# Finer-grained start-up of the first weight units, and a reworked matmul sequence for the three-pass products

A Trainium2 kernel in raw Bass, reviewed for correctness before it was run.

## The reference

~~~python
import math
import jax
import jax.numpy as jnp
from jax import lax
import numpy as np
D_MODEL = 2048
BATCH = 1
SEQ = 256
DEPTH = 1
RET_QK_DIM = 128
RET_V_DIM = 256
RET_HEADS = D_MODEL // RET_V_DIM
RET_QK_WIDTH = RET_HEADS * RET_QK_DIM
RET_WIDTH = RET_HEADS * RET_V_DIM
CHUNK = 128
DIFF_HEAD_DIM = 128
DIFF_V_DIM = 2 * DIFF_HEAD_DIM
DIFF_HEADS = D_MODEL // DIFF_V_DIM
DIFF_QK_WIDTH = DIFF_HEADS * 2 * DIFF_HEAD_DIM
DIFF_WIDTH = DIFF_HEADS * DIFF_V_DIM
Q_BLOCK = 128
ROPE_THETA = 10000.0
NORM_EPS = 1e-6
SUBLN_EPS = 1e-5
SPLIT_SIZES = (RET_QK_WIDTH, RET_QK_WIDTH, RET_WIDTH, RET_WIDTH,
               DIFF_QK_WIDTH, DIFF_QK_WIDTH, DIFF_WIDTH, DIFF_WIDTH,
               D_MODEL, D_MODEL)
SPLIT_POINTS = tuple(int(v) for v in np.cumsum(SPLIT_SIZES)[:-1])
IN_WIDTH = int(sum(SPLIT_SIZES))
kernel_name = 'hybrid_retention_diffattn_gated_block'
def rmsnorm(x, w, eps):
    xf = x.astype(jnp.float32)
    y = xf * lax.rsqrt(jnp.mean(xf * xf, axis=-1, keepdims=True) + eps)
    if w is not None:
        y = y * w.astype(jnp.float32)
    return y.astype(x.dtype)
def rotary_tables(pos, inv_freq, dtype):
    ang = pos[:, None] * inv_freq[None, :]
    emb = jnp.concatenate([ang, ang], axis=-1)
    return jnp.cos(emb).astype(dtype)[:, None, :], jnp.sin(emb).astype(dtype)[:, None, :]
def rotate_half(x):
    x1, x2 = jnp.split(x, 2, axis=-1)
    return jnp.concatenate([-x2, x1], axis=-1)
def apply_rotary(x, cos, sin):
    return x * cos + rotate_half(x) * sin
def retention(q, k, v):
    b, s, h, dk = q.shape
    dv = v.shape[-1]
    n = s // CHUNK
    log_gamma = jnp.log1p(-jnp.exp2(-5.0 - jnp.arange(h, dtype=jnp.float32)))
    qc = q.reshape(b, n, CHUNK, h, dk)
    kc = k.reshape(b, n, CHUNK, h, dk)
    vc = v.reshape(b, n, CHUNK, h, dv)
    idx = jnp.arange(CHUNK, dtype=jnp.float32)
    rel = idx[:, None] - idx[None, :]
    decay_mask = jnp.where(rel >= 0.0,
                           jnp.exp(log_gamma[:, None, None] * jnp.maximum(rel, 0.0)[None]),
                           0.0)
    scores = jnp.einsum('bnqhd,bnkhd->bnhqk', qc, kc) * decay_mask
    o_intra = jnp.einsum('bnhqk,bnkhe->bnqhe', scores, vc)
    zeta = jnp.exp(log_gamma[None, :] * (CHUNK - 1.0 - idx)[:, None])
    kv = jnp.einsum('bnkhd,bnkhe->bnhde', kc, vc * zeta[:, :, None])
    chunk_decay = jnp.exp(log_gamma * CHUNK)[:, None, None]
    def step(state, kv_i):
        return state * chunk_decay + kv_i, state
    init = jnp.zeros((b, h, dk, dv), kv.dtype)
    _, prev = lax.scan(step, init, jnp.moveaxis(kv, 1, 0))
    prev = jnp.moveaxis(prev, 0, 1)
    xi = jnp.exp(log_gamma[None, :] * (idx + 1.0)[:, None])
    o_cross = jnp.einsum('bnqhd,bnhde->bnqhe', qc, prev) * xi[:, :, None]
    return (o_intra + o_cross).reshape(b, s, h, dv)
def diff_attention(q, k, v, lam):
    b, s, h, _, d = q.shape
    n = s // Q_BLOCK
    qb = (q * (d ** -0.5)).reshape(b, n, Q_BLOCK, h, 2, d)
    qb = jnp.moveaxis(qb, 1, 0)
    key_pos = jnp.arange(s)
    def block(args):
        q_blk, i = args
        q_pos = i * Q_BLOCK + jnp.arange(Q_BLOCK)
        scores = jnp.einsum('bqhcd,bkhcd->bhcqk', q_blk, k).astype(jnp.float32)
        causal = key_pos[None, :] <= q_pos[:, None]
        scores = jnp.where(causal, scores, -jnp.inf)
        probs = jax.nn.softmax(scores, axis=-1)
        attn = probs[:, :, 0] - lam * probs[:, :, 1]
        return jnp.einsum('bhqk,bkhe->bqhe', attn.astype(v.dtype), v)
    out = lax.map(block, (qb, jnp.arange(n)))
    return jnp.moveaxis(out, 0, 1).reshape(b, s, h, 2 * d)
def setup_inputs(seed: int = 0) -> dict:
    key = jax.random.key(seed)
    ks = jax.random.split(key, 12)
    f32 = jnp.float32
    x = jax.random.normal(ks[0], (BATCH, SEQ, D_MODEL), f32)
    norm_w = 1.0 + 0.02 * jax.random.normal(ks[1], (DEPTH, D_MODEL), f32)
    w_in = jax.random.normal(ks[2], (DEPTH, D_MODEL, IN_WIDTH), f32) * D_MODEL ** -0.5
    w_ret_up = jax.random.normal(ks[3], (DEPTH, RET_WIDTH, D_MODEL), f32) * RET_WIDTH ** -0.5
    w_diff_up = jax.random.normal(ks[4], (DEPTH, DIFF_WIDTH, D_MODEL), f32) * DIFF_WIDTH ** -0.5
    w_out = jax.random.normal(ks[5], (DEPTH, D_MODEL, D_MODEL), f32) * D_MODEL ** -0.5
    lambda_q1 = 0.1 * jax.random.normal(ks[6], (DEPTH, DIFF_HEAD_DIM), f32)
    lambda_k1 = 0.1 * jax.random.normal(ks[7], (DEPTH, DIFF_HEAD_DIM), f32)
    lambda_q2 = 0.1 * jax.random.normal(ks[8], (DEPTH, DIFF_HEAD_DIM), f32)
    lambda_k2 = 0.1 * jax.random.normal(ks[9], (DEPTH, DIFF_HEAD_DIM), f32)
    subln_w = 1.0 + 0.02 * jax.random.normal(ks[10], (DEPTH, DIFF_V_DIM), f32)
    final_norm_w = 1.0 + 0.02 * jax.random.normal(ks[11], (D_MODEL,), f32)
    return {'x': x, 'norm_w': norm_w, 'w_in': w_in, 'w_ret_up': w_ret_up,
            'w_diff_up': w_diff_up, 'w_out': w_out, 'lambda_q1': lambda_q1,
            'lambda_k1': lambda_k1, 'lambda_q2': lambda_q2, 'lambda_k2': lambda_k2,
            'subln_w': subln_w, 'final_norm_w': final_norm_w}
def reference(x, norm_w, w_in, w_ret_up, w_diff_up, w_out, lambda_q1, lambda_k1,
              lambda_q2, lambda_k2, subln_w, final_norm_w):
    b, s, _ = x.shape
    pos = jnp.arange(s, dtype=jnp.float32)
    ret_inv_freq = jnp.exp(-math.log(10000.0) * jnp.linspace(0.0, 1.0, RET_QK_DIM // 2, dtype=jnp.float32))
    rope_inv_freq = ROPE_THETA ** (-jnp.arange(0, DIFF_HEAD_DIM, 2, dtype=jnp.float32) / DIFF_HEAD_DIM)
    ret_cos, ret_sin = rotary_tables(pos, ret_inv_freq, x.dtype)
    rope_cos, rope_sin = rotary_tables(pos, rope_inv_freq, x.dtype)
    h = x
    for l in range(DEPTH):
        xn = rmsnorm(h, norm_w[l], NORM_EPS)
        proj = xn @ w_in[l]
        (rq, rk, rv, rz, dq, dk, dv, dz, g_ret, g_diff) = jnp.split(proj, SPLIT_POINTS, axis=-1)
        rq = apply_rotary(rq.reshape(b, s, RET_HEADS, RET_QK_DIM), ret_cos, ret_sin)
        rk = apply_rotary(rk.reshape(b, s, RET_HEADS, RET_QK_DIM) * (RET_QK_DIM ** -0.5), ret_cos, ret_sin)
        rv = rv.reshape(b, s, RET_HEADS, RET_V_DIM)
        o_ret = retention(rq, rk, rv).astype(h.dtype)
        o_ret = rmsnorm(o_ret, None, NORM_EPS).reshape(b, s, RET_WIDTH)
        o_ret = o_ret * jax.nn.silu(rz)
        dq = apply_rotary(dq.reshape(b, s, 2 * DIFF_HEADS, DIFF_HEAD_DIM), rope_cos, rope_sin)
        dk = apply_rotary(dk.reshape(b, s, 2 * DIFF_HEADS, DIFF_HEAD_DIM), rope_cos, rope_sin)
        dq = dq.reshape(b, s, DIFF_HEADS, 2, DIFF_HEAD_DIM)
        dk = dk.reshape(b, s, DIFF_HEADS, 2, DIFF_HEAD_DIM)
        dv = dv.reshape(b, s, DIFF_HEADS, DIFF_V_DIM)
        lam_init = 0.8 - 0.6 * math.exp(-0.3 * l)
        lam = (jnp.exp(jnp.sum(lambda_q1[l].astype(jnp.float32) * lambda_k1[l].astype(jnp.float32)))
               - jnp.exp(jnp.sum(lambda_q2[l].astype(jnp.float32) * lambda_k2[l].astype(jnp.float32)))
               + lam_init)
        o_diff = diff_attention(dq, dk, dv, lam).astype(h.dtype)
        o_diff = rmsnorm(o_diff, subln_w[l], SUBLN_EPS) * (1.0 - lam_init)
        o_diff = o_diff.reshape(b, s, DIFF_WIDTH) * jax.nn.silu(dz)
        mixed = (jax.nn.sigmoid(g_ret) * (o_ret @ w_ret_up[l])
                 + jax.nn.sigmoid(g_diff) * (o_diff @ w_diff_up[l]))
        h = h + mixed @ w_out[l]
    return rmsnorm(h, final_norm_w, NORM_EPS)
_drawn_inputs = setup_inputs
def setup_inputs(seed=0):
    import zlib
    import numpy as np
    out = dict(_drawn_inputs(seed))
    spreads = {}
    factors = {'norm_w': 3.48,
     'lambda_q1': 30.988,
     'lambda_q2': 4.15,
     'lambda_k2': 5.648,
     'subln_w': 22.432,
     'final_norm_w': 8.457,
     'lambda_k1': 2.671}
    for name, (base, spread) in spreads.items():
        noise = np.random.default_rng([zlib.crc32(name.encode()), seed]).standard_normal(out[name].shape)
        drawn = base * np.exp(spread * noise) if base else spread * noise
        out[name] = jnp.asarray(drawn.astype(out[name].dtype))
    for name, factor in factors.items():
        out[name] = (out[name] * factor).astype(out[name].dtype)
    return out
~~~

## The kernel before

This version passed the check below.

Parts that the change does not touch are left out, as marked.

~~~python
from contextlib import ExitStack
import numpy as np
import concourse.bass as bass
from concourse import mybir
P = 128
F32 = mybir.dt.float32
F32R = mybir.dt.float32r
ALU = mybir.AluOpType
ACT = mybir.ActivationFunctionType
AX_X = mybir.AxisListType.X
TOKENS, D = 256, 2048
BLOCKS = TOKENS // P
KT = D // P
COLS = 512
KU = 2
UNITS = KT // KU
RING = 4
AHEAD = 3
GROUPS_D = D // COLS
HALF = COLS // 2
QK = 128
V = 256
HEADS = D // V
QT = COLS // QK
RQ, RK, RV, RZ = 0, 1024, 2048, 4096
DQ, DK, DV, DZ = 6144, 8192, 10240, 12288
G_RET, G_DIFF = 14336, 16384
LAM_INIT = 0.2
NORM_EPS, SUBLN_EPS = 1e-6, 1e-5
MOST_NEGATIVE = -3.4028234663852886e38
RET_ITS, RET_G = 2, 8
UP_ITS, UP_G = 2, 2
DIFF_ITS, DIFF_G = 4, 5
U_RET = 0
U_UP = U_RET + RET_ITS * RET_G * UNITS
U_DIFF = U_UP + UP_ITS * UP_G * UNITS
U_TAIL = U_DIFF + DIFF_ITS * DIFF_G * UNITS
U_OUT = U_TAIL + GROUPS_D * UNITS
U_END = U_OUT + GROUPS_D * UNITS
X_HALVES = 2
X_NORM_STEPS = 3
FIRST = UNITS - AHEAD
HALVED = 3
ROTATE_Q, ROTATE_K = (13, 10), (17, 16)
SQUARE = 32
STRIPS = P // SQUARE
TURN = 16 * STRIPS
WARM_UPS = 7
TURN_LAG = AHEAD + RING + 1
def first_order():
    for g in range(3):
        yield g, 0
    for u in range(1, UNITS // 2):
        for g in range(2):
            yield g, u
    for g in range(2):
        for u in range(UNITS // 2, UNITS):
            yield g, u
    for u in range(1, UNITS):
        yield 2, u
ORDER = tuple(first_order())
X_PAIR_AT = {ORDER.index((0, j)): j for j in range(UNITS)}
def unit_at(n):
    return ORDER[n] if n < len(ORDER) else (n // UNITS, n % UNITS)
def weight_groups():
    for it in range(RET_ITS):
        for first, step in ((RQ, COLS), (RK, COLS), (RZ, 2 * COLS), (RZ + COLS, 2 * COLS), (RV, 2 * COLS),
                            (RV + COLS, 2 * COLS), (G_RET, 2 * COLS), (G_RET + COLS, 2 * COLS)):
            yield "in", it * step + first
    for j in range(GROUPS_D):
        yield "ret_up", j * COLS
    for it in range(DIFF_ITS):
        for first in (DQ, DK, DZ, DV, G_DIFF):
            yield "in", it * COLS + first
    for name in ("diff_up", "out"):
        for j in range(GROUPS_D):
# ... lines 77 to 97 left out
def build(nc, x, x_t, norm_w, w_in, w_ret_up, w_diff_up, w_out, lambda_q1, lambda_k1, lambda_q2,
# ... lines 99 to 102 left out
    with ExitStack() as ctx:
        def sb(name, shape, dt=F32):
            return ctx.enter_context(nc.sbuf_tensor(name, shape, dt))
        def sem(name):
            return ctx.enter_context(nc.semaphore(name))
# ... lines 108 to 156 left out
        bank = [ctx.enter_context(nc.psum_tensor(f"bank{b}", [P, COLS], F32)) for b in range(8)]
# ... lines 158 to 225 left out
        def keys_hi(a):
            return ot_hi[:, KT - QT:KT, :].rearrange("p k t -> p (k t)")[:, a * 3 * P:(a + 1) * 3 * P]
        def keys_lo(a):
            return ot_lo[:, KT - QT:KT, :].rearrange("p k t -> p (k t)")[:, a * 3 * P:(a + 1) * 3 * P]
        def attn_strips(a):
            return attn_t(a).rearrange("p (i x r) -> p x i r", i=STRIPS, x=3)
# ... lines 232 to 240 left out
        def by_strips(t):
            return t.rearrange("p k (s r) -> p k s r", r=SQUARE)
        left_hi, left_lo = ot_hi[:, KT - QT:KT, :], ot_lo[:, KT - QT:KT, :]
        def rows_of(t, b):
            return t[:, :, b * P:(b + 1) * P].rearrange("p m (i r) -> p m i r", r=SQUARE)
        def by_heads(strips):
            return strips.rearrange("p (i m r) -> p m i r", m=QT, r=SQUARE)
        def right_strips(b):
            return zs[:, b, COLS:2 * COLS]
        def right_whole(b, m):
            return right_strips(b).rearrange("p (i m r) -> p m i r", m=QT, r=SQUARE)[:, m, :, :]
        def left_strips(b):
            return normed[:, b, :, :, :].rearrange("p e b t -> p (e b t)")
        def load_x_t(eng, j, pairs):
            ks = slice(KU * j, KU * (j + pairs))
            eng.dma_start(xt_raw[:, ks, :], x_t[:, ks, :]).then_inc(xt_landed[j], 16)
        def load_rope(eng, kinds, landed):
            eng.dma_start(rope_sb[:, kinds, :, :], rope[kinds].rearrange("s (b p) c -> p s b c", p=P)) \
               .then_inc(landed, 16)
        block = ctx.enter_context(nc.Block())
        @block.sync
        def _(sp):
            def load_unit(w, n, u, col):
                s = n % RING
                sp.wait_ge(units_split, 2 * (n + 1))
                if n == 0:
                    sp.dma_start(xt_raw[:, 0, :], x_t[:, 0, :]).then_inc(first_x_landed, 16)
                    sp.dma_start(raw[:, s, 0, :], w[:, 0, col:col + COLS]).then_inc(half_landed[0], 16)
                    sp.dma_start(xt_raw[:, 1:KU, :], x_t[:, 1:KU, :]).then_inc(xt_landed[0], 16)
                    sp.dma_start(raw[:, s, 1:KU, :], w[:, 1:KU, col:col + COLS]).then_inc(raw_landed[s], 16)
                elif n < HALVED:
                    sp.dma_start(raw[:, s, 0, :], w[:, 0, col:col + COLS]).then_inc(half_landed[n], 16)
                    sp.dma_start(raw[:, s, 1:KU, :], w[:, 1:KU, col:col + COLS]).then_inc(raw_landed[s], 16)
                else:
                    sp.dma_start(raw[:, s, :, :], w[:, u * KU:(u + 1) * KU, col:col + COLS]) \
                      .then_inc(raw_landed[s], 16)
            def turn(slot, event, dst, size):
                sp.wait_ge(squares_ready[slot], event + 1)
                for i in range(STRIPS):
                    rows = slice(i * SQUARE, (i + 1) * SQUARE)
                    sp.dma_start(dst[:, i, :], squares_t[rows, slot, 0:STRIPS * size].rearrange("c (j e) -> c j e", j=STRIPS)) \
                      .then_inc(turned[slot], 16)
            def turn_right(b, event):
                turn(b, event, right_strips(b).rearrange("p (i e) -> p i e", i=STRIPS), P)
            def turn_left(b, event):
                turn(b, event, left_strips(b).rearrange("p (i e) -> p i e", i=STRIPS), P)
            def turn_head(m, event, head):
                if head >= 2:
                    sp.wait_ge(ot_lo_ready, head - 1)
                turn(m % 2, event, rot[:, m % 2, :].rearrange("p (i e) -> p i e", i=STRIPS), P)
            def turn_attn(a, event):
                turn(a, event, attn_t(a).rearrange("p (i e) -> p i e", i=STRIPS), 3 * SQUARE)
            def turn_mixed(j, b):
                if j:
                    sp.wait_ge(mt_lo_ready, 2 * j)
                turn(b, tail_turns(j), rot[:, b, :].rearrange("p (i e) -> p i e", i=STRIPS), P)
            groups = tuple(weight_groups())
            for turn_of in range(len(groups)):
                for n in range(turn_of * UNITS, (turn_of + 1) * UNITS):
                    g, u = unit_at(n)
                    name, col = groups[g]
                    behind = n - TURN_LAG
                    if U_RET <= behind < U_UP:
# ... lines 304 to 321 left out
                    if U_TAIL <= behind < U_OUT + UNITS:
                        j, u_behind = (behind - U_TAIL) // UNITS - 1, (behind - U_TAIL) % UNITS
                        if j >= 0 and u_behind == 1:
                            for b in range(BLOCKS):
                                turn_mixed(j, b)
# ... lines 327 to 331 left out
                    if n in (11, 12):
                        b = n - 11
                        sp.dma_start(gate[:, b, :], x[b * P:(b + 1) * P, :]).then_inc(x_landed, 16)
                    if n == 13:
                        load_rope(sp, slice(0, 1), rope_landed[0])
                    if n == 33:
                        load_rope(sp, slice(1, 3), rope_landed[1])
                    if n == 19:
                        sp.wait_ge(x_squared, BLOCKS)
                        sp.dma_start(decay_sb, decay).then_inc(decay_landed, 16)
                    if n == 34:
                        sp.dma_start(sub08[:, :], subln_w.broadcast_to([P, V])).then_inc(tables_landed, 16)
                        sp.dma_start(causal_sb[:], causal).then_inc(tables_landed, 16)
                    if n == 35:
                        for i, row in enumerate((lambda_q1, lambda_k1, lambda_q2, lambda_k2)):
                            sp.dma_start(lam_row(i), row.broadcast_to([P, P])).then_inc(lambda_landed, 16)
            for b in range(BLOCKS):
                for i in range(GROUPS_D // 2):
                    for y_ready in (y_even, y_odd):
                        c = {y_even: (0, 3), y_odd: (1, 2)}[y_ready][i]
                        sp.wait_ge(y_ready, b * (GROUPS_D // 2) + i + 1)
                        cols = slice(c * COLS, (c + 1) * COLS)
                        sp.dma_start(out[b * P:(b + 1) * P, cols], mixed[:, b, cols]).then_inc(stored, 16)
            sp.wait_ge(stored, 16 * BLOCKS * GROUPS_D)
        @block.gpsimd
        def _(pool):
# ... lines 358 to 409 left out
        def _(act):
# ... lines 411 to 413 left out
            def split_hi(n, u):
                s = u % RING
                act.wait_ge(units_done, n + 1)
                act.wait_ge(raw_landed[s], (n - s) * 4 + 16)
                act.activation(w_hi[:, s, :, :], raw[:, s, :, :], ACT.Copy).then_inc(hi_ready, 1)
            def group_done(n_last):
                act.wait_ge(units_done, n_last + (RING + 1))
            def sigmoid_z(n_last, banks, half):
                group_done(n_last)
# ... lines 423 to 432 left out
            def read_keys_hi(a, src, dst):
                act.activation(dst, src, ACT.Copy).then_inc(keys_hi_ready, 1)
            def sigmoid_gate(n_last, banks, dst, col):
                group_done(n_last)
                for b in range(BLOCKS):
                    act.activation(dst[:, b, col:col + COLS], bank[banks + b][:, :], ACT.Sigmoid,
                                   scale=x_rstd[:, b:b + 1]) \
                       .then_inc(drained[banks + b], 1)
            def squares(m, fills):
                act.wait_ge(filled[6 + m % 2], fills + 1)
                for b in range(BLOCKS):
                    last = act.activation(junk[:, m % 2, b * V:(b + 1) * V], bank[6 + m % 2][:, b * V:(b + 1) * V], ACT.Square,
                                          scale=V ** -0.5, accum_out=ss[:, m % 2, b:b + 1])
                last.then_inc(squares_done, 1)
            def round_strips(dst, strips, b, event, ready):
                act.wait_ge(turned[b], TURN * (event + 1))
# ... lines 449 to 452 left out
            def read_ot_hi(m, head, event):
                act.wait_ge(turned[m % 2], TURN * (event + 1))
                act.activation(ot_hi[:, head * 2:head * 2 + 2, :].rearrange("p k (b i r) -> p (k b) i r", b=BLOCKS, i=STRIPS),
                               head_t(m), ACT.Copy) \
                   .then_inc(ot_hi_ready, 1)
            def xt_hi_tile(k):
                act.activation(xt_hi[:, k, :], xt_raw[:, k, :], ACT.Copy, scale=norm_col[:, k:k + 1]) \
                   .then_inc(xt_hi_ready, 1)
            def square_x(b):
                act.wait_ge(x_landed, 16 * (b + 1))
                for h in range(X_HALVES):
                    part = gate[:, b, h * (D // X_HALVES):(h + 1) * (D // X_HALVES)]
                    last = act.activation(part, part, ACT.Square, accum_out=x_part[:, h, b:b + 1])
                last.then_inc(x_squared, 1)
            act.wait_ge(norm_w_landed, 16)
            act.wait_ge(first_x_landed, 16)
            xt_hi_tile(0)
            act.wait_ge(half_landed[0], 16)
            act.activation(w_hi[:, 0, 0, :], raw[:, 0, 0, :], ACT.Copy).then_inc(half_hi_ready, 1)
            act.wait_ge(xt_landed[0], 16)
            for k in range(1, KU):
                xt_hi_tile(k)
            act.wait_ge(raw_landed[0], 16)
            act.activation(w_hi[:, 0, 1:KU, :], raw[:, 0, 1:KU, :], ACT.Copy).then_inc(hi_ready, 1)
            def xt_hi_pair(j):
                act.wait_ge(xt_landed[xt_chunk(j)], 16)
                for k in range(KU * j, KU * (j + 1)):
                    xt_hi_tile(k)
            for n in range(1, HALVED):
                act.wait_ge(half_landed[n], 16)
                act.activation(w_hi[:, n, 0, :], raw[:, n, 0, :], ACT.Copy).then_inc(half_hi_ready, 1)
                act.wait_ge(raw_landed[n], 16)
                act.activation(w_hi[:, n, 1:KU, :], raw[:, n, 1:KU, :], ACT.Copy).then_inc(hi_ready, 1)
            for n in range(HALVED, UNITS):
                if n in X_PAIR_AT:
                    xt_hi_pair(X_PAIR_AT[n])
                split_hi(n, n)
            for it in range(RET_ITS):
                n0 = it * (RET_G * UNITS) + U_RET
                for s in range(FIRST, FIRST + RET_G * UNITS):
                    if s == RET_G * UNITS:
                        sigmoid_gate(n0 + 63, 2, mixed, it * (2 * COLS) + COLS)
                    if n0 + (s + AHEAD) in X_PAIR_AT:
                        xt_hi_pair(X_PAIR_AT[n0 + (s + AHEAD)])
                    split_hi(n0 + (s + AHEAD), (s + AHEAD) % UNITS)
                    if it == 0 and s in (10, 11):
                        square_x(s - 10)
                    if s in (ROTATE_Q[it] + 4, ROTATE_Q[it] + 5):
                        b = s - (ROTATE_Q[it] + 4)
                        round_strips(right_hi, right_strips(b), b, ret_turns(it, 0), right_hi_ready)
                    if s in (ROTATE_K[it] + 4, ROTATE_K[it] + 5):
                        b = s - (ROTATE_K[it] + 4)
                        round_strips(left_hi, left_strips(b), b, ret_turns(it, 1), left_hi_ready)
                    if s == 22:
                        copy_left(1)
                    if s == 24:
                        act.wait_ge(x_norm_step, X_NORM_STEPS)
                        sigmoid_z(n0 + 23, 0 if it else 4, 0)
                    if s == 32:
                        sigmoid_z(n0 + 31, 2, 1)
# ... lines 513 to 538 left out
            for it in range(DIFF_ITS):
                n0 = it * (DIFF_G * UNITS) + U_DIFF
                for s in range(FIRST, FIRST + DIFF_G * UNITS):
# ... lines 542 to 553 left out
                    if s in (24, 26):
                        a = (s - 24) // 2
                        act.wait_ge(neg_max_ready, it * 2 + (a + 1))
                        for j, (c0, c1) in enumerate(((0, 256), (256, 512), (512, 640), (640, 768))):
                            p = probs[:, a * 6 * P + c0:a * 6 * P + c1]
                            last = act.activation(p, p, ACT.Exp, bias=neg_max[:, a, j:j + 1],
                                                  accum_out=row_sum[:, a, j:j + 1])
                        last.then_inc(exp_done, 1)
                    if s == 27:
                        sigmoid_z(n0 + 23, 0, 0)
# ... lines 564 to 608 left out
        def _(dve):
# ... lines 610 to 612 left out
            def split_lo(n, u):
                s = u % RING
                dve.wait_ge(hi_ready, n + 1)
                dve.tensor_tensor(w_lo[:, s, :, :], raw[:, s, :, :], w_hi[:, s, :, :].bitcast(F32), ALU.subtract) \
                   .then_inc(units_split, 2)
            def group_done(n_last):
                dve.wait_ge(units_done, n_last + (RING + 1))
            def turn_squares(slot, event, src, size, mixed_up, words_apart):
                if event:
# ... lines 622 to 648 left out
            def read_v_lo(count, banks, half):
                for b in range(BLOCKS):
                    cols = slice(half * COLS, (half + 1) * COLS)
                    dve.wait_ge(v_hi_ready, count + (b + 1))
                    dve.scalar_tensor_tensor(out=v_lo[:, b, cols], in0=bank[banks + b][:, :], scalar=x_rstd[:, b:b + 1],
                                             in1=v_hi[:, b, cols].bitcast(F32), op0=ALU.mult, op1=ALU.subtract) \
                       .then_inc(drained[banks + b], 1)
            def read_keys_lo(count, src, hi, dst):
                dve.wait_ge(keys_hi_ready, count + 1)
                dve.tensor_tensor(dst, src, hi.bitcast(F32), ALU.subtract).then_inc(keys_lo_ready, 1)
            def strips_rest(dst, hi, strips, b, hi_ready, count, ready):
                dve.wait_ge(hi_ready, count + 1)
                dve.tensor_tensor(rows_of(dst, b), by_heads(strips), rows_of(hi, b).bitcast(F32), ALU.subtract) \
                   .then_inc(ready, 1)
            def gate_z(count, banks, half, freed):
                for b in range(BLOCKS):
                    z = zs[:, b, half * COLS:(half + 1) * COLS]
                    dve.wait_ge(z_sigmoid, count + (b + 1))
                    dve.scalar_tensor_tensor(out=z, in0=z, scalar=x_rstd[:, b:b + 1], in1=bank[banks + b][:, :],
                                             op0=ALU.mult, op1=ALU.mult).then_inc(drained[freed + b], 1)
            def norm_head(m, head, zcol, uses, event):
                src = bank[6 + m % 2]
                dve.wait_ge(rstd_ready, head + 1)
                for b in range(BLOCKS):
                    last = dve.scalar_tensor_tensor(
                        out=normed[:, m % 2, :, b, :], in0=src[:, b * V:(b + 1) * V].rearrange("p (e t) -> p e t", t=P),
                        scalar=rstd[:, m % 2, b:b + 1], in1=zs[:, b, zcol:zcol + V].rearrange("p (e t) -> p e t", t=P),
                        op0=ALU.mult, op1=ALU.mult)
                last.then_inc(drained[6 + m % 2], 1)
                dve.wait_ge(drained[6 + m % 2], uses + 1)
                turn_squares(m % 2, event, normed[:, m % 2, :, :, :].rearrange("p e b t -> p (e b t)"), P, True, False)
            def read_ot_lo(m, head, count):
                dve.wait_ge(ot_hi_ready, count + 1)
                lo = ot_lo[:, head * 2:head * 2 + 2, :].rearrange("p k (b i r) -> p (k b) i r", b=BLOCKS, i=STRIPS)
                hi = ot_hi[:, head * 2:head * 2 + 2, :].rearrange("p k (b i r) -> p (k b) i r", b=BLOCKS, i=STRIPS)
                dve.tensor_tensor(lo, head_t(m), hi.bitcast(F32), ALU.subtract) \
                   .then_inc(ot_lo_ready, 1)
            def xt_lo_tile(k):
                dve.wait_ge(xt_hi_ready, k + 1)
                dve.scalar_tensor_tensor(out=xt_lo[:, k, :], in0=xt_raw[:, k, :], scalar=norm_col[:, k:k + 1],
                                         in1=xt_hi[:, k, :].bitcast(F32), op0=ALU.mult, op1=ALU.subtract) \
                   .then_inc(xt_lo_ready, 1)
            xt_lo_tile(0)
            dve.wait_ge(half_hi_ready, 1)
            dve.tensor_tensor(w_lo[:, 0, 0, :], raw[:, 0, 0, :], w_hi[:, 0, 0, :].bitcast(F32), ALU.subtract) \
               .then_inc(units_split, 1)
            for k in range(1, KU):
                xt_lo_tile(k)
            dve.wait_ge(hi_ready, 1)
            dve.tensor_tensor(w_lo[:, 0, 1:KU, :], raw[:, 0, 1:KU, :], w_hi[:, 0, 1:KU, :].bitcast(F32), ALU.subtract) \
               .then_inc(units_split, 1)
            for n in range(1, HALVED):
                dve.wait_ge(half_hi_ready, n + 1)
                dve.tensor_tensor(w_lo[:, n, 0, :], raw[:, n, 0, :], w_hi[:, n, 0, :].bitcast(F32), ALU.subtract) \
                   .then_inc(units_split, 1)
                dve.wait_ge(hi_ready, n + 1)
                dve.tensor_tensor(w_lo[:, n, 1:KU, :], raw[:, n, 1:KU, :], w_hi[:, n, 1:KU, :].bitcast(F32), ALU.subtract) \
                   .then_inc(units_split, 1)
            for n in range(HALVED, UNITS):
                if n in X_PAIR_AT:
                    for k in range(KU * X_PAIR_AT[n], KU * (X_PAIR_AT[n] + 1)):
                        xt_lo_tile(k)
                split_lo(n, n)
            for it in range(RET_ITS):
                n0 = it * (RET_G * UNITS) + U_RET
                q0, k0 = ROTATE_Q[it], ROTATE_K[it]
                for s in range(FIRST, FIRST + RET_G * UNITS):
                    if n0 + (s + AHEAD) in X_PAIR_AT:
                        for k in range(KU * X_PAIR_AT[n0 + (s + AHEAD)], KU * (X_PAIR_AT[n0 + (s + AHEAD)] + 1)):
                            xt_lo_tile(k)
                    split_lo(n0 + (s + AHEAD), (s + AHEAD) % UNITS)
                    if s == q0:
                        dve.wait_ge(rope_ready, BLOCKS)
                    if s in (q0, q0 + 1):
                        group_done(n0 + q0 - 1 if it == 0 else n0 + 7)
                        rotate(0, it * 4 + (s - q0), 0, ret_uses(it, 0), s - q0, ret_turns(it, 0))
                    if s in (ROTATE_Q[it] + 4, ROTATE_Q[it] + 5):
                        b = s - (ROTATE_Q[it] + 4)
                        strips_rest(right_lo, right_hi, right_strips(b), b, right_hi_ready, it * 2 + b, right_lo_ready)
                    if s in (ROTATE_K[it] + 4, ROTATE_K[it] + 5):
                        b = s - (ROTATE_K[it] + 4)
                        strips_rest(left_lo, left_hi, left_strips(b), b, left_hi_ready, it * 2 + b, left_lo_ready)
                    if s in (k0, k0 + 1):
                        group_done(n0 + k0 - 1)
                        rotate(0, it * 4 + (2 + s - k0), 2, ret_uses(it, 0), s - k0, ret_turns(it, 1))
                    for m in {25: (0, 1), 28: (2, 3)}.get(s, ()):
                        if m == 0:
                            dve.wait_ge(decay_landed, 16)
                        src = bank[6 + m % 2]
                        dve.wait_ge(filled[6 + m % 2], ret_uses(it, m // 2) + 1)
                        head = decay_sb[:, it * 4 + m, :]
# ... lines 740 to 742 left out
                    if s == 26:
                        gate_z(it * 4, 0 if it else 4, 0, 0)
                    if s == 33:
                        gate_z(it * 4 + 2, 2, 1, 2)
# ... lines 747 to 764 left out
            for i in range(2):
                last = dve.tensor_tensor_reduce(out=lam_row(4 + i), in0=lam_row(2 * i), in1=lam_row(2 * i + 1), scale=1.0,
                                                scalar=0.0, op0=ALU.mult, op1=ALU.add, accum_out=lam_dot[:, i:i + 1])
            last.then_inc(lam_step, 1)
            dve.wait_ge(tables_landed, 16 * 2)
            dve.tensor_scalar(sub08[:, :], sub08[:, :], 1.0 - LAM_INIT, None, ALU.mult).then_inc(sub_ready, 1)
            def merge_ret(n_last, banks, col):
                group_done(n_last)
                for b in range(BLOCKS):
                    part = mixed[:, b, col:col + COLS]
                    dve.tensor_tensor(part, part, bank[banks + b][:, :], ALU.mult).then_inc(drained[banks + b], 1)
            for it in range(UP_ITS):
                n0 = it * (UP_G * UNITS) + U_UP
# ... lines 778 to 786 left out
            for it in range(DIFF_ITS):
                n0 = it * (DIFF_G * UNITS) + U_DIFF
                for s in range(FIRST, FIRST + DIFF_G * UNITS):
# ... lines 790 to 807 left out
                    if s in (23, 25):
                        a = (s - 23) // 2
                        for src, keys, c0, j0 in ((6, 2 * P, 0, 0), (7, P, 4 * P, 2)):
                            dve.wait_ge(filled[src], diff_fills_67(it, a) + 1)
                            dve.sem_inc(scores_seen, 1)
                            for c in range(2):
                                p0 = a * 6 * P + c0 + c * keys
                                last = dve.tensor_tensor_reduce(
                                    out=probs[:, p0:p0 + keys], in0=bank[src][:, c * keys:(c + 1) * keys],
                                    in1=causal_sb[:, 2 * P - keys:2 * P], scale=1.0, scalar=MOST_NEGATIVE,
                                    op0=ALU.add, op1=ALU.max, accum_out=row_max[:, a, j0 + c:j0 + c + 1])
                            last.then_inc(drained[src], 1)
                        dve.wait_ge(drained[6], diff_uses_high(it, a + 1) + 1)
                        dve.wait_ge(drained[7], diff_uses_high(it, a + 1) + 1)
# ... lines 822 to 877 left out
            def add_residual(j, b):
                cols = slice(j * COLS, (j + 1) * COLS)
                bk = tail_banks(j) + b
                dve.tensor_tensor(gate[:, b, cols], gate[:, b, cols], bank[bk][:, :], ALU.add).then_inc(h_ready, 1)
                dve.wait_ge(h_ready, 2 * j + b + 1)
                dve.sem_inc(drained[bk], 1)
            for s in range(FIRST, 2 * GROUPS_D * UNITS):
# ... lines 885 to 887 left out
                if 1 <= g <= GROUPS_D:
# ... lines 889 to 892 left out
                    if u == 4:
                        read_mt_lo(g - 1, 0)
                        read_mt_lo(g - 1, 1)
                if g > GROUPS_D and u == 0:
                    dve.wait_ge(x_again, 32)
                    group_done(U_TAIL + g * UNITS - 1)
                    for b in range(BLOCKS):
                        add_residual(g - GROUPS_D - 1, b)
            j = GROUPS_D - 1
            cols = slice(j * COLS, (j + 1) * COLS)
            final_w = zs[:, :, :].rearrange("p b n -> p (b n)")
            dve.wait_ge(h_squared, 2 * j)
# ... lines 905 to 907 left out
            for b in range(BLOCKS):
                dve.wait_ge(filled[tail_banks(j) + b], 2)
                add_residual(j, b)
                first = slice(j * COLS, j * COLS + HALF)
                dve.tensor_tensor_reduce(out=mixed[:, b, first], in0=gate[:, b, first], in1=gate[:, b, first], scale=1.0,
                                         scalar=0.0, op0=ALU.mult, op1=ALU.add, accum_out=h_ss[:, b, j:j + 1]) \
                   .then_inc(h_norm_step, 1)
                dve.wait_ge(h_norm_step, 4 * b + 3)
                dve.tensor_scalar(h_more[:, b:b + 1], h_ss[:, b, j:j + 1], 1.0 / D, h_most[:, b:b + 1], ALU.mult, ALU.add) \
                   .then_inc(h_norm_step, 1)
                dve.wait_ge(h_norm_step, 4 * b + 4)
                dve.wait_ge(h_squared, 2 * j + b + 1)
                dve.tensor_scalar(h_ms[:, b:b + 1], h_ss[:, b, j + 1:j + 2], 1.0 / D, h_more[:, b:b + 1], ALU.mult, ALU.add) \
                   .then_inc(h_norm_step, 1)
                if b == 0:
                    dve.wait_ge(h_weighted, 2 * j)
                dve.wait_ge(h_norm_step, 4 * b + 6)
                y = mixed[:, b, 0:COLS]
                dve.tensor_scalar(y, y, h_rstd[:, b:b + 1], None, ALU.mult).then_inc(y_even, 1)
                dve.scalar_tensor_tensor(out=mixed[:, b, cols], in0=gate[:, b, cols], scalar=h_rstd[:, b:b + 1],
                                         in1=final_w[:, cols], op0=ALU.mult, op1=ALU.mult).then_inc(y_even, 1)
        @block.tensor
        def _(pe):
            pe.sem_inc(units_done, RING)
            for b in range(8):
                pe.sem_inc(filled[b], 1)
            def start_group(banks, uses):
                for b in range(BLOCKS):
                    pe.wait_ge(drained[banks + b], uses)
            def unit(n, u, banks, left_hi, left_lo):
                for kk in range(KU):
                    if n in X_PAIR_AT:
                        pe.wait_ge(xt_lo_ready, KU * u + kk + 1)
                    if kk == 0 or u == 0:
                        pe.wait_ge(units_split, 2 * n + (2 * RING + (1 if u == 0 and kk == 0 else 2)))
                    for b in range(BLOCKS):
                        mm = three_passes(n % RING, u, kk, banks + b, b, left_hi, left_lo)
                mm.then_inc(units_done, 1)
            def three_passes(s, u, kk, bk, b, left_hi, left_lo):
                k = u * KU + kk
                hi, lo = left_hi[:, k, b * P:(b + 1) * P], left_lo[:, k, b * P:(b + 1) * P]
                pe.matmul(bank[bk][:, :], hi, w_hi[:, s, kk, :], start=k == 0, stop=False)
                pe.matmul(bank[bk][:, :], hi, w_lo[:, s, kk, :], start=False, stop=False)
                return pe.matmul(bank[bk][:, :], lo, w_hi[:, s, kk, :], start=False, stop=k == KT - 1)
            def keys_by_v(dst, a, x, b, v_col, start, stop):
                hi, lo = keys_hi(a)[:, x * P:(x + 1) * P], keys_lo(a)[:, x * P:(x + 1) * P]
                cols = slice(v_col, v_col + V)
                pe.matmul(dst, hi, v_hi[:, b, cols], start=start, stop=False)
                pe.matmul(dst, hi, v_lo[:, b, cols], start=False, stop=False)
                return pe.matmul(dst, lo, v_hi[:, b, cols], start=False, stop=stop)
            def weights_by_v(dst, a, v_col, q0k0, q1k0, q1k1):
                keys_by_v(dst[:, 0:V], a, q0k0, 0, v_col, True, True)
                keys_by_v(dst[:, V:2 * V], a, q1k0, 0, v_col, True, False)
                return keys_by_v(dst[:, V:2 * V], a, q1k1, 1, v_col, False, True)
            def scores(dst, m, left_block, b0, b1):
                left, right = slice(left_block * P, (left_block + 1) * P), slice(b0 * P, b1 * P)
                pe.matmul(dst, left_hi[:, m, left], right_hi[:, m, right], start=True, stop=False)
                pe.matmul(dst, left_hi[:, m, left], right_lo[:, m, right], start=False, stop=False)
                return pe.matmul(dst, left_lo[:, m, left], right_hi[:, m, right], start=False, stop=True)
            pe.wait_ge(ident_ready, 2)
            for i in range(WARM_UPS):
                pe.matmul(bank[7][:, 0:P], ident[:, :], ident[:, :], start=True, stop=True)
            for it in range(RET_ITS):
                n0 = it * (RET_G * UNITS) + U_RET
                for s in range(RET_G * UNITS):
                    g, u = unit_at(s) if it == 0 else (s // UNITS, s % UNITS)
                    banks = 4 if it == 0 and g == 2 else 2 * (g % 2)
                    if u == 0:
                        start_group(banks, 1 if banks == 4 else ret_uses(it, g // 2))
                    unit(n0 + s, u, banks, xt_hi, xt_lo)
                    if s in (24, 27):
                        for m in range(2 * (s // 27), 2 * (s // 27) + 2):
                            pe.wait_ge(right_lo_ready, BLOCKS * (it + 1))
                            pe.wait_ge(left_lo_ready, BLOCKS * (it + 1))
                            pe.wait_ge(drained[6 + m % 2], ret_uses(it, m // 2))
                            dst = bank[6 + m % 2]
                            scores(dst[:, 0:2 * P], m, 0, 0, 2)
                            pe.wait_ge(left_whole_ready, it + 1)
                            pe.matmul(dst[:, 2 * P:3 * P], left_whole[:, m, :], right_whole(1, m), start=True, stop=True) \
                              .then_inc(filled[6 + m % 2], 1)
                    if s in (43, 51):
                        for m in range(2 * (s // 51), 2 * (s // 51) + 2):
# ... lines 990 to 992 left out
                            pe.wait_ge(keys_lo_ready, it * 4 + (m + 1))
                            weights_by_v(bank[6 + m % 2], m % 2, m * V, 0, 1, 2) \
                                .then_inc(filled[6 + m % 2], 1)
            pe.wait_ge(ot_lo_ready, HEADS)
# ... lines 997 to 1003 left out
            for it in range(DIFF_ITS):
                n0 = it * (DIFF_G * UNITS) + U_DIFF
                for s in range(DIFF_G * UNITS):
# ... lines 1007 to 1011 left out
                    if s in (22, 24):
# ... lines 1013 to 1018 left out
                        for c in range(2):
                            mm = scores(bank[6][:, c * 2 * P:(c + 1) * 2 * P], 2 * a + c, 1, 0, 2)
                        mm.then_inc(filled[6], 1)
                        for c in range(2):
                            mm = pe.matmul(bank[7][:, c * P:(c + 1) * P], left_whole[:, 2 * a + c, :], right_whole(0, 2 * a + c),
                                           start=True, stop=True)
                        mm.then_inc(filled[7], 1)
                    if s == 34:
                        for a in range(2):
# ... lines 1028 to 1046 left out
            for b in range(BLOCKS):
                for u in range(UNITS - RING, UNITS):
                    if b == 0:
                        pe.wait_ge(units_split, 2 * (U_END - UNITS + u + (RING + 1)))
                    for kk in range(KU):
                        mm = three_passes(u % RING, u, kk, tail_banks(GROUPS_D - 1) + b, b, xt_hi, xt_lo)
                mm.then_inc(filled[tail_banks(GROUPS_D - 1) + b], 1)
def xt_chunk(j):
    return j if j < 4 else j - j % 2
# ... lines 1056 to 1072 left out
_INS = ["x", "x_t", "norm_w", "w_in", "w_ret_up", "w_diff_up", "w_out", "lambda_q1", "lambda_k1", "lambda_q2",
        "lambda_k2", "subln_w", "final_norm_w"]
def kernel(**inputs):
# ... lines 1076 to 1091 left out
    args = [nc.dram_tensor(f"{n}_dram", a.shape, mybir.dt.from_np(a.dtype), kind="ExternalInput").ap()
            for n, a in arrays.items()]
    out = nc.dram_tensor("out_dram", (TOKENS, D), F32, kind="ExternalOutput").ap()
# ... lines 1095 to 1098 left out
~~~

## The change

The change shortens the kernel's start. Four units instead of three are loaded and split in halves, and the very first k tile runs each of its three products as soon as its own operands exist, with fewer warm-up matmuls in front. The rotation of the transposed x tiles into the high/low split follows the new half-unit order on the Scalar and Vector engines. Each three-pass product is also issued as two 64-row halves of the contraction, so that the array works on separate row groups while accumulating the same sum.

~~~diff
--- before.py
+++ after.py
@@ -39,14 +39,14 @@
 U_END = U_OUT + GROUPS_D * UNITS
 X_HALVES = 2
 X_NORM_STEPS = 3
 FIRST = UNITS - AHEAD
-HALVED = 3
+HALVED = 4
 ROTATE_Q, ROTATE_K = (13, 10), (17, 16)
 SQUARE = 32
 STRIPS = P // SQUARE
 TURN = 16 * STRIPS
-WARM_UPS = 7
+WARM_UPS = 5
 TURN_LAG = AHEAD + RING + 1
 def first_order():
     for g in range(3):
         yield g, 0
@@ -268,10 +268,11 @@
                     sp.dma_start(raw[:, s, 0, :], w[:, 0, col:col + COLS]).then_inc(half_landed[0], 16)
                     sp.dma_start(xt_raw[:, 1:KU, :], x_t[:, 1:KU, :]).then_inc(xt_landed[0], 16)
                     sp.dma_start(raw[:, s, 1:KU, :], w[:, 1:KU, col:col + COLS]).then_inc(raw_landed[s], 16)
                 elif n < HALVED:
-                    sp.dma_start(raw[:, s, 0, :], w[:, 0, col:col + COLS]).then_inc(half_landed[n], 16)
-                    sp.dma_start(raw[:, s, 1:KU, :], w[:, 1:KU, col:col + COLS]).then_inc(raw_landed[s], 16)
+                    k = u * KU
+                    sp.dma_start(raw[:, s, 0, :], w[:, k, col:col + COLS]).then_inc(half_landed[n], 16)
+                    sp.dma_start(raw[:, s, 1:KU, :], w[:, k + 1:k + KU, col:col + COLS]).then_inc(raw_landed[s], 16)
                 else:
                     sp.dma_start(raw[:, s, :, :], w[:, u * KU:(u + 1) * KU, col:col + COLS]) \
                       .then_inc(raw_landed[s], 16)
             def turn(slot, event, dst, size):
@@ -478,10 +479,16 @@
                 act.wait_ge(xt_landed[xt_chunk(j)], 16)
                 for k in range(KU * j, KU * (j + 1)):
                     xt_hi_tile(k)
             for n in range(1, HALVED):
+                if n in X_PAIR_AT:
+                    act.wait_ge(xt_landed[X_PAIR_AT[n]], 16)
+                    xt_hi_tile(KU * X_PAIR_AT[n])
                 act.wait_ge(half_landed[n], 16)
                 act.activation(w_hi[:, n, 0, :], raw[:, n, 0, :], ACT.Copy).then_inc(half_hi_ready, 1)
+                if n in X_PAIR_AT:
+                    for k in range(KU * X_PAIR_AT[n] + 1, KU * (X_PAIR_AT[n] + 1)):
+                        xt_hi_tile(k)
                 act.wait_ge(raw_landed[n], 16)
                 act.activation(w_hi[:, n, 1:KU, :], raw[:, n, 1:KU, :], ACT.Copy).then_inc(hi_ready, 1)
             for n in range(HALVED, UNITS):
                 if n in X_PAIR_AT:
@@ -697,11 +704,16 @@
             dve.wait_ge(hi_ready, 1)
             dve.tensor_tensor(w_lo[:, 0, 1:KU, :], raw[:, 0, 1:KU, :], w_hi[:, 0, 1:KU, :].bitcast(F32), ALU.subtract) \
                .then_inc(units_split, 1)
             for n in range(1, HALVED):
+                if n in X_PAIR_AT:
+                    xt_lo_tile(KU * X_PAIR_AT[n])
                 dve.wait_ge(half_hi_ready, n + 1)
                 dve.tensor_tensor(w_lo[:, n, 0, :], raw[:, n, 0, :], w_hi[:, n, 0, :].bitcast(F32), ALU.subtract) \
                    .then_inc(units_split, 1)
+                if n in X_PAIR_AT:
+                    for k in range(KU * X_PAIR_AT[n] + 1, KU * (X_PAIR_AT[n] + 1)):
+                        xt_lo_tile(k)
                 dve.wait_ge(hi_ready, n + 1)
                 dve.tensor_tensor(w_lo[:, n, 1:KU, :], raw[:, n, 1:KU, :], w_hi[:, n, 1:KU, :].bitcast(F32), ALU.subtract) \
                    .then_inc(units_split, 1)
             for n in range(HALVED, UNITS):
@@ -933,23 +945,42 @@
                 pe.sem_inc(filled[b], 1)
             def start_group(banks, uses):
                 for b in range(BLOCKS):
                     pe.wait_ge(drained[banks + b], uses)
+            def first_tile(banks):
+                pe.wait_ge(xt_hi_ready, 1)
+                pe.wait_ge(half_hi_ready, 1)
+                for b in range(BLOCKS):
+                    pe.matmul(bank[banks + b][:, :], xt_hi[:, 0, b * P:(b + 1) * P], w_hi[:, 0, 0, :], start=True, stop=False)
+                pe.wait_ge(xt_lo_ready, 1)
+                for b in range(BLOCKS):
+                    pe.matmul(bank[banks + b][:, :], xt_lo[:, 0, b * P:(b + 1) * P], w_hi[:, 0, 0, :], start=False, stop=False)
+                pe.wait_ge(units_split, 2 * RING + 1)
+                for b in range(BLOCKS):
+                    pe.matmul(bank[banks + b][:, :], xt_hi[:, 0, b * P:(b + 1) * P], w_lo[:, 0, 0, :], start=False, stop=False)
             def unit(n, u, banks, left_hi, left_lo):
                 for kk in range(KU):
+                    if n == 0 and kk == 0:
+                        first_tile(banks)
+                        continue
                     if n in X_PAIR_AT:
                         pe.wait_ge(xt_lo_ready, KU * u + kk + 1)
-                    if kk == 0 or u == 0:
-                        pe.wait_ge(units_split, 2 * n + (2 * RING + (1 if u == 0 and kk == 0 else 2)))
+                    if n < HALVED:
+                        pe.wait_ge(units_split, 2 * n + (2 * RING + 1 + kk))
+                    elif kk == 0:
+                        pe.wait_ge(units_split, 2 * n + (2 * RING + 2))
                     for b in range(BLOCKS):
                         mm = three_passes(n % RING, u, kk, banks + b, b, left_hi, left_lo)
                 mm.then_inc(units_done, 1)
             def three_passes(s, u, kk, bk, b, left_hi, left_lo):
                 k = u * KU + kk
-                hi, lo = left_hi[:, k, b * P:(b + 1) * P], left_lo[:, k, b * P:(b + 1) * P]
-                pe.matmul(bank[bk][:, :], hi, w_hi[:, s, kk, :], start=k == 0, stop=False)
-                pe.matmul(bank[bk][:, :], hi, w_lo[:, s, kk, :], start=False, stop=False)
-                return pe.matmul(bank[bk][:, :], lo, w_hi[:, s, kk, :], start=False, stop=k == KT - 1)
+                for rows in (slice(0, P // 2), slice(P // 2, P)):
+                    first, last = k == 0 and rows.start == 0, k == KT - 1 and rows.start > 0
+                    hi, lo = left_hi[rows, k, b * P:(b + 1) * P], left_lo[rows, k, b * P:(b + 1) * P]
+                    pe.matmul(bank[bk][:, :], hi, w_hi[rows, s, kk, :], start=first, stop=False)
+                    pe.matmul(bank[bk][:, :], hi, w_lo[rows, s, kk, :], start=False, stop=False)
+                    mm = pe.matmul(bank[bk][:, :], lo, w_hi[rows, s, kk, :], start=False, stop=last)
+                return mm
             def keys_by_v(dst, a, x, b, v_col, start, stop):
                 hi, lo = keys_hi(a)[:, x * P:(x + 1) * P], keys_lo(a)[:, x * P:(x + 1) * P]
                 cols = slice(v_col, v_col + V)
                 pe.matmul(dst, hi, v_hi[:, b, cols], start=start, stop=False)
~~~

## The check

The check is the build for the chip, then a run in the instruction-level simulator with its race detector on. The run must end, and the outputs must be finite and agree with the reference within bounds. The ways it can end:

A. it passes
B. a data race: two accesses to the same memory (SBUF, PSUM or DRAM) that nothing orders, a PSUM bank conflict among them
C. a semaphore race: a wait that different increments can meet, or an increment or clear that is not ordered with a wait and can change what the wait sees
D. deadlock or hang: instructions wait on each other for ever, whether the build finds the cycle, the simulator stops, or the run times out
E. NaN or inf turns up in an output or on the way
F. wrong values: finite, but they differ from the reference by more than the check allows
G. a read of memory that was never written or still holds another tile's data, or an access out of bounds
H. the build refuses the kernel: no space, an operand or instruction that the hardware rules do not allow, or a check of the builder such as low-precision accumulation
I. the chip stops the program with an error

## The review, before the run

**Order of units.** `ORDER` begins (0,0), (1,0), (2,0), (0,1), so `X_PAIR_AT` is {0:0, 3:1, 5:2, 7:3, 9:4, 10:5, 11:6, 12:7}. With `HALVED = 4`, unit 3 is the first halved unit with u = 1 and with an x pair. The new `k = u * KU` gives 2, so the loads take `w[:, 2]` and `w[:, 3:4]`, which is correct. The old literal 0 would have been wrong here.

**DMA semaphores.** Unit 3 adds 16 to `half_landed[3]` and 16 to `raw_landed[3]`. Unit 7 later waits for (7-3)*4+16 = 32 on `raw_landed[3]`, which still fits. The list `half_landed` is declared in an omitted part and must follow `HALVED`. Slot 3 is fresh at n = 3, so losing the `units_done` wait of `split_hi` is harmless.

**ACT to DVE.** The x tiles still run k = 0, 1, 2, 3 on both engines, so `dve.wait_ge(xt_hi_ready, k + 1)` names the right tile. For unit 3, `half_hi_ready` reaches 4 and `hi_ready` reaches 4. Each engine waits in the order in which the other produces, so there is no cycle.

**DVE to PE.** `units_split` starts at 8. Unit 0 waits for 9 and 10, unit 1 for 11 and 12, unit 3 for 15 and 16, and unit 4 for 18. These match +1 per half up to unit 3 and +2 from `split_lo` after it. `xt_lo_ready` is awaited at 3 and 4 for unit 3. SP's `2 * (n + 1)` is unaffected.

**first_tile.** Its high product needs `xt_hi_ready >= 1` and `half_hi_ready >= 1`. The low-x product needs `xt_lo_ready >= 1`, and the low-w product needs `2 * RING + 1`. All four operands are covered. Both banks get `start=True` once, and `kk == 1` follows with `start=False` because k = 1. The last matmul of `kk == 1` carries `units_done`.

**Accumulation flags.** In `three_passes`, `first` is true only for rows 0–63 at k = 0, and `last` only for rows 64–127 at k = 15. Every output has 128 partitions, so the start clears all quadrants and the second half adds. The mathematics is unchanged and all slices are in range. Start partitions 0 and 64 are legal row positions.

**Row halves sharing a bank (least trusted).** `for rows in (slice(0, P // 2), slice(P // 2, P))` makes the operands start at partition 0 and then 64, so the two halves are different row tiles of the array. Both write `bank[bk][:, :]`.

The sequence is three matmuls on row groups 0–1, then three on row groups 2–3, with no wait between them. The third of the first half and the first of the second half use disjoint row groups, so the array may run them together. The Trainium skill, in "TensorE: Matmul & The Clock Gate", gives about 4 ns between the starts of such tiles. A 512-column matmul lasts over 200 ns, so the two overlap almost entirely.

The Trainium skill's "PSUM — Partial Sum Buffer" says that different row tiles may not access one PSUM bank at the same time, that software must order them, and that such a pair measured as a collision error from four fp32 columns up. Here the pair shares the bank, all four quadrants and 512 columns.

In-order completion does not help, because the writes are concurrent in between. The seam first occurs in unit 0 at `kk == 1` and recurs in each later call, roughly 1,500 times. The old code used all 128 rows, so consecutive matmuls shared row groups and could not overlap this way. The seams between calls change bank (`banks + b`) and are safe.

What remains open is whether the race detector models row tiles of one engine. If it treats all PE matmuls as strictly ordered, the run passes.

**Others.** `WARM_UPS = 5` touches only bank 7 before its first use. Numerics differ only in summation order.

Chances: A 0.31, B 0.54, C 0.02, D 0.02, E 0.01, F 0.02, G 0.01, H 0.05, I 0.02.

Forecast: B

## The result

The version failed with a data race.

~~~text
PsumBankConflict: PSUM bank conflict (core 0): PE WRITE(bank0) and the earlier PE WRITE(bank0) both use PSUM bank 0, partitions 0-31, and nothing orders them: the earlier instruction is PE instruction #14 and engine PE is only synchronized with PE instructions through #0. PSUM collision: two Tensor Engine matmuls from different row tiles (stationary operands at SBUF partitions 0 and 64, tiling mode 64x128) write the same PSUM bank quadrant (partitions 0-127 and 0-127) without ordering. The PE array runs different row tiles of one tiling mode concurrently; on trn2 this is NRT error 1004 (PSUM_COLLISION) at 4 or more fp32 columns per matmul and silently wrong sums at 1-2 columns. Order the two with a semaphore wait, or put them on different banks. (neuron-cc's scheduler fences such pairs, in a pass concourse does not run; Tile serializes the accesses to each PSUM bank.)
Prior Instruction I-4561 :  PE Matmult out=[dt.float32@bank0_set:[[512, 128], [1, 512]]] in=[dt.float32r@w_hi_set+512:[[4096, 64], [1, 512]], dt.float32r@xt_lo_set+256:[[4096, 64], [1, 128]]] start_tensor_calc=False stop_tensor_calc=False tile_size=(64, 128) tile_position=(0, 0) 
Current Instruction I-4562 :  PE Matmult out=[dt.float32@bank0_set:[[512, 128], [1, 512]]] in=[dt.float32r@w_hi_set+262656:[[4096, 64], [1, 512]], dt.float32r@xt_hi_set+262400:[[4096, 64], [1, 128]]] start_tensor_calc=False stop_tensor_calc=False tile_size=(64, 128) tile_position=(64, 0) 
~~~

## The repair

A later version passed the same check. Against the failing version:

~~~diff
--- before.py
+++ after.py
@@ -967,25 +967,22 @@
                     if n < HALVED:
                         pe.wait_ge(units_split, 2 * n + (2 * RING + 1 + kk))
                     elif kk == 0:
                         pe.wait_ge(units_split, 2 * n + (2 * RING + 2))
                     for b in range(BLOCKS):
                         mm = three_passes(n % RING, u, kk, banks + b, b, left_hi, left_lo)
                 mm.then_inc(units_done, 1)
             def three_passes(s, u, kk, bk, b, left_hi, left_lo):
                 k = u * KU + kk
-                for rows in (slice(0, P // 2), slice(P // 2, P)):
-                    first, last = k == 0 and rows.start == 0, k == KT - 1 and rows.start > 0
-                    hi, lo = left_hi[rows, k, b * P:(b + 1) * P], left_lo[rows, k, b * P:(b + 1) * P]
-                    pe.matmul(bank[bk][:, :], hi, w_hi[rows, s, kk, :], start=first, stop=False)
-                    pe.matmul(bank[bk][:, :], hi, w_lo[rows, s, kk, :], start=False, stop=False)
-                    mm = pe.matmul(bank[bk][:, :], lo, w_hi[rows, s, kk, :], start=False, stop=last)
-                return mm
+                hi, lo = left_hi[:, k, b * P:(b + 1) * P], left_lo[:, k, b * P:(b + 1) * P]
+                pe.matmul(bank[bk][:, :], hi, w_hi[:, s, kk, :], start=k == 0, stop=False)
+                pe.matmul(bank[bk][:, :], hi, w_lo[:, s, kk, :], start=False, stop=False)
+                return pe.matmul(bank[bk][:, :], lo, w_hi[:, s, kk, :], start=False, stop=k == KT - 1)
             def keys_by_v(dst, a, x, b, v_col, start, stop):
                 hi, lo = keys_hi(a)[:, x * P:(x + 1) * P], keys_lo(a)[:, x * P:(x + 1) * P]
                 cols = slice(v_col, v_col + V)
                 pe.matmul(dst, hi, v_hi[:, b, cols], start=start, stop=False)
                 pe.matmul(dst, hi, v_lo[:, b, cols], start=False, stop=False)
                 return pe.matmul(dst, lo, v_hi[:, b, cols], start=False, stop=stop)
             def weights_by_v(dst, a, v_col, q0k0, q1k0, q1k1):
                 keys_by_v(dst[:, 0:V], a, q0k0, 0, v_col, True, True)
                 keys_by_v(dst[:, V:2 * V], a, q1k0, 0, v_col, True, False)
~~~

## Why

**The fault.** `for rows in (slice(0, P // 2), slice(P // 2, P)):` splits the contraction into two halves of 64 partitions. The matmuls of the first half take operands that start at partition 0, and those of the second half at partition 64. These are two row tiles of the array, as the tool prints: `tile_size=(64, 128) tile_position=(0, 0)` and `tile_position=(64, 0)`. Both halves write the same `bank[bk][:, :]`, and nothing stands between them.

**Which pair it was.** The operands in the message identify the trip.
- The prior instruction reads `w_hi_set+512` and `xt_lo_set+256`. A `w_hi` row holds RING * KU * COLS = 4096 words, so +512 is slot 0, `kk` = 1. An x row tile is 256 words, so +256 is k = 1 with b = 0.
- This is the third matmul of the first half: `lo` by `w_hi`.
- The current instruction reads `w_hi_set+262656`, which is 64 * 4096 + 512, and `xt_hi_set+262400`, which is 64 * 4096 + 256. It is the same k, b and slot from partition 64: the first matmul of the second half.

So the conflict is at the first seam of the first `three_passes` call, in unit 0 at `kk` = 1. Tile `kk` = 0 goes through `first_tile`, which uses all 128 rows and raised nothing.

The tool says the Tensor Engine "is only synchronized with PE instructions through #0". Both matmuls are in one queue, but queue order does not count as ordering between different row tiles of one tiling mode. The flags are not at issue: with or without `start`, the second write may reach the bank while the first is still writing.

**How far it reaches.** Every call has the same inner seam. The last loop of the tensor block adds another: there `b` is the outer loop, so consecutive calls on `tail_banks(GROUPS_D - 1) + b` go from rows 64–127 back to rows 0–63 on one bank. The run stopped at the first pair, so no later conflict is shown.

**The repair.** It removes the `rows` loop and restores three matmuls over `left_hi[:, k, ...]` and `w_hi[:, s, kk, :]`, with `start=k == 0` and `stop=k == KT - 1`. Every matmul of the call now occupies all row groups, so two of them are never in different row tiles. This is a cure: the hazardous pairs no longer exist, in the tail loop as well, and no wait was added to quiet the checker.

**What is unrelated.** The repair touches nothing else. `HALVED = 4`, `WARM_UPS = 5`, the `k = u * KU` loads, the reordered x tiles on both engines, `first_tile` and the new `units_split` waits all remain in the version that passed.

**Not settled.** No run shows whether separate banks for the two halves, or a wait between them, would also pass. No timing is shown for the split.

## On a chip

Yes, by the documented rule a run on a chip would be hit: the Trainium skill, in "PSUM — Partial Sum Buffer", reports that two TensorE writes from different row tiles of one tiling mode into one bank and quadrant raise error 1004 from four fp32 columns per matmul, and these write 512. The tool message states the same for trn2. This kernel was not run on a chip.

## The review in hindsight

The review was right. The deciding step was to ask which row groups the third matmul of the first half and the first of the second half occupy, and to see that they are disjoint while `bank[bk][:, :]` is the same. The tool named exactly that pair, at the place the review gave: unit 0 at `kk == 1`. It also rightly refused to accept in-order completion as ordering.

One step was wrong. "The seams between calls change bank (`banks + b`) and are safe" is right about the change of bank inside `unit`, where `b` is the innermost loop; no run shows whether those seams are safe, since calls two apart share a bank again. It was not checked against the second caller, the last loop of the tensor block, which reads `for b in range(BLOCKS):` outside and `for kk in range(KU):` inside. There each `b` makes 4 units × 2 = 8 calls in a row on one bank, so seven seams per `b` go from partition 64 back to partition 0 on the same bank. Someone who repaired only the inner seam on the strength of that sentence would have left these. The error did not affect the forecast.

The doubt left open, whether the race detector models row tiles of one engine, is answered by the run: it does.

## What to carry to other kernels

When a change slices a matmul's contraction by partition, work out the row tile of each piece and the PSUM bank it writes. Two matmuls from different row tiles of one tiling mode into one bank and quadrant must be ordered, consecutive or not, and issue order on the Tensor Engine is not enough; the tool's message names a semaphore wait or different banks, and the repair here went back to full-height matmuls. Check the seams in every caller of the changed helper, because loop order decides whether neighbouring calls share a bank.
